# A change to a kernel

A Trainium2 kernel in raw Bass. Each change is traced through the code before it is run; then its result is given, and at the end why.

## The inputs

From the reference program:

~~~python
D_MODEL = 1024
BATCH = 1
SEQ = 128
DEPTH = 2
DEC_BATCH = 1
DEC_SEQ = 1024
PAST_LEN = 128
GRID_W = 64
HEAD_DIM = 64
ATT_HEADS = 8
ATT_KV_HEADS = 2
ATT_GROUP = ATT_HEADS // ATT_KV_HEADS
ATT_WIDTH = ATT_HEADS * HEAD_DIM
KV_WIDTH = ATT_KV_HEADS * HEAD_DIM
M_HEADS = 4
M_DIM = 64
M_WIDTH = M_HEADS * M_DIM
G_GROUPS = 4
G_WIDTH = D_MODEL - ATT_WIDTH - M_WIDTH
CHUNK = 128
Q_BLOCK = 128
D_FF = 4 * D_MODEL
ROPE_BASE = 10000.0
EPS = 1e-6
DEEPNORM_ALPHA = (2 * DEPTH) ** 0.25
DEEPNORM_BETA = (8 * DEPTH) ** -0.25
PROJ_SIZES = (ATT_WIDTH, KV_WIDTH, KV_WIDTH, M_WIDTH, M_WIDTH, M_WIDTH, M_WIDTH, 4 * M_HEADS, G_WIDTH, G_WIDTH)
PROJ_WIDTH = ATT_WIDTH + 2 * KV_WIDTH + 4 * M_WIDTH + 4 * M_HEADS + 2 * G_WIDTH
kernel_name = "hybrid_diffusion_prefix_step"
_drawn_inputs = setup_inputs
def setup_inputs(seed: int = 0) -> dict:
    key = jax.random.key(seed)
    ks = jax.random.split(key, 32)
    nrm = lambda k, shape, s: jax.random.normal(k, shape, jnp.float32) * s
    D = D_MODEL
    gate_off = jnp.array([0.0, 3.0, 0.0, 3.0], jnp.float32)[None, :, None]
    return {
        "x_prompt": nrm(ks[0], (BATCH, SEQ, D), 1.0),
        "x_sample": nrm(ks[1], (DEC_BATCH, DEC_SEQ, D), 1.0),
        "c": nrm(ks[2], (DEC_BATCH, D), 1.0),
        "cache_attn_k": nrm(ks[3], (DEC_BATCH, DEPTH, PAST_LEN, ATT_KV_HEADS, HEAD_DIM), 1.0),
        "cache_attn_v": nrm(ks[4], (DEC_BATCH, DEPTH, PAST_LEN, ATT_KV_HEADS, HEAD_DIM), 1.0),
        "state_mlstm_C": nrm(ks[5], (DEC_BATCH, DEPTH, 2, M_HEADS, M_DIM, M_DIM), 0.1),
        "state_mlstm_n": nrm(ks[6], (DEC_BATCH, DEPTH, 2, M_HEADS, M_DIM), 0.1),
        "state_mlstm_m": nrm(ks[7], (DEC_BATCH, DEPTH, 2, M_HEADS), 0.5),
        "c_ctx": nrm(ks[8], (D,), 1.0),
        "w_mod": nrm(ks[9], (DEPTH, D, 6 * D), 0.5 * D ** -0.5),
        "b_mod": nrm(ks[10], (DEPTH, 6 * D), 0.1),
        "w_in": nrm(ks[11], (DEPTH, D, PROJ_WIDTH), D ** -0.5),
        "q_norm_g": 1.0 + nrm(ks[12], (DEPTH, HEAD_DIM), 0.1),
        "k_norm_g": 1.0 + nrm(ks[13], (DEPTH, HEAD_DIM), 0.1),
        "mlstm_gate_b": gate_off + nrm(ks[14], (DEPTH, 4, M_HEADS), 0.3),
        "gmlp_ln_g": 1.0 + nrm(ks[15], (DEPTH, G_WIDTH), 0.1),
        "gmlp_ln_b": nrm(ks[16], (DEPTH, G_WIDTH), 0.02),
        "gmlp_ws": nrm(ks[17], (DEPTH, G_GROUPS, CHUNK, CHUNK), CHUNK ** -0.5),
        "gmlp_bs": 1.0 + nrm(ks[18], (DEPTH, G_GROUPS, CHUNK), 0.1),
        "w_out": nrm(ks[19], (DEPTH, D, D), DEEPNORM_BETA * D ** -0.5),
        "ln1_g": 1.0 + nrm(ks[20], (DEPTH, D), 0.1),
        "ln1_b": nrm(ks[21], (DEPTH, D), 0.02),
        "w_ff1": nrm(ks[22], (DEPTH, D, D_FF), D ** -0.5),
        "w_ff2": nrm(ks[23], (DEPTH, D_FF, D), DEEPNORM_BETA * D_FF ** -0.5),
        "ln2_g": 1.0 + nrm(ks[24], (DEPTH, D), 0.1),
        "ln2_b": nrm(ks[25], (DEPTH, D), 0.02),
    }
def setup_inputs(seed=0):
    import zlib
    import numpy as np
    out = dict(_drawn_inputs(seed))
    spreads = {}
    factors = {'cache_attn_k': 8.0,
     'cache_attn_v': 8.0,
     'state_mlstm_C': 8.0,
     'state_mlstm_n': 8.0,
     'state_mlstm_m': 8.0,
     'q_norm_g': 8.0,
     'gmlp_ln_g': 3.964,
     'gmlp_ln_b': 8.0,
     'gmlp_bs': 4.636}
    for name, (base, spread) in spreads.items():
        noise = np.random.default_rng([zlib.crc32(name.encode()), seed]).standard_normal(out[name].shape)
        drawn = base * np.exp(spread * noise) if base else spread * noise
        out[name] = jnp.asarray(drawn.astype(out[name].dtype))
    for name, factor in factors.items():
        out[name] = (out[name] * factor).astype(out[name].dtype)
    return out
~~~

## The kernel

This version passes the check below. Parts that the changes do not touch are left out, as marked.

~~~python
from contextlib import ExitStack
import numpy as np
import concourse.bass as bass
from concourse import mybir
ALU = mybir.AluOpType
ACT = mybir.ActivationFunctionType
AX = mybir.AxisListType
F32 = mybir.dt.float32
F32R = mybir.dt.float32r
P = 128
D = 1024
KT = D // P
SEQ = 128
DEC_SEQ = 1024
NS = DEC_SEQ // P
NT = NS + 1
TOK = NT * P
GRP = 3 * P
NL = 2
HD = 64
HQ, HKV = 8, 2
HG = HQ // HKV
MH = 4
FF = 4 * D
HC = 4 * P
NFF = FF // HC
W = 512
EPS = 1e-6
# ... lines 29 to 35 stand in the diff
G_IN, G_OUT, G_FF = 5, 2, 2 * NFF
GROUPS = G_IN + G_OUT + G_FF
RAW = 4
# ... lines 39 to 49 left out
START = 8
# ... lines 51 to 77 left out
C_ID, C_MF, C_MB, C_BM, C_SEL, C_SELP = 0, 128, 256, 384, 514, 514 + 8
# ... lines 79 to 125 left out
def build(nc, x_in, cond, w_mod, m_slots, b_mod, b_cols, w_slots, consts, rope, cache_k, cache_v, state0, row_in,
# ... lines 127 to 131 left out
    with ExitStack() as ctx:
        a_w = 16512
        a_b = a_w + (2 * SLOTS + RAW) * W * 4
        a_z = a_b + NT * ZW * 4
# ... lines 136 to 138 left out
        def region(start, end):
            free = [start]
            def place(name, shape, dt=F32, rows=P):
                t = nc.alloc_sbuf_tensor_at(name, [rows, *shape], dt, offset=free[0])
                free[0] += (int(np.prod(shape)) * 4 + 31) // 32 * 32
                assert free[0] <= end, (name, free[0] - end)
                return t
            return place
# ... lines 147 to 169 left out
        lnb2 = put("lnb2", [2, D])
# ... lines 171 to 179 left out
        gate2 = put("gate2", [2, D])
        lcol2 = put("lcol2", [2, KT])
        put = region(a_z, a_z + NT * W * 4)
        for m in (1, 2):
            f_hi[m], f_lo[m] = put(f"f_hi{m}", [TOK], F32R), put(f"f_lo{m}", [TOK], F32R)
        for m, o in enumerate((a_z + NT * W * 4, a_z, a_z + 2 * TOK * 4)):
            f_sq[m] = region(o + TOK * 4, o + 2 * TOK * 4)(f"f_sq{m}", [TOK])
        put = region(a_a, a_m)
        hi_f, lo_f = put("hi_f", [KT, TOK]), put("lo_f", [KT, TOK])
        put = region(a_a, a_m)
        put = region(a_a, a_m)
        hi = put("hi", [KT, TOK], F32R)
        lo = put("lo", [KT, TOK], F32R)
        put = region(a_z, a_a)
        r_r = put("r_r", [TOK], rows=ROWS)
# ... lines 195 to 200 stand in the diff
        wt = put("wt", [2, MH, P])
        wt2 = put("wt2", [2, MH, P])
        gt = region(a_z + 11456, a_wt2)("gt", [3, P])
        vext = put("vext", [MH, VE])
        kT = put("kT", [2, P])
        qbd = put("qbd", [2, 2, P])
        a_hn = a_wt2 + 2 * MH * P * 4 + 1056 + 1024 + 2048
        hn = put("hn", [2, MH, VE])
        hh = put("hh", [2, MH, HD])
        stg = put("stg", [2, W])
        selc = put("selc", [2 * MH])
        selr = put("selr", [2 * MH], F32R)
        mrow = put("mrow", [5, NT], rows=ROWS)
        dec = put("dec", [8, 2, 2])
        den = put("den", [2, 2, MH])
        wst = put("wst", [4, P])
        glnb = put("glnb", [2, 256])
        bst = put("bst", [4])
        gk = put("gk", [HD])
        put = region(a_hn, a_hn + 2080)
        selp = put("selp", [4, P])
        put = region(a_hn, a_hn + 4128)
        ktmp = put("ktmp", [5, HKV, HD])
# ... lines 224 to 240 left out
        ident = put("ident", [P])
# ... lines 242 to 258 left out
        lcol = put("lcol", [2, KT])
# ... lines 260 to 287 left out
        ps = ctx.enter_context(nc.psum_tensor("ps", [P, 8, 512], F32))
# ... lines 289 to 302 left out
        S = dict((n, sem(n)) for n in names)
        w_ld = [sem(f"w_ld{j}") for j in range(RAW)]
        x_ld = [sem(f"x_ld{j}") for j in range(3)]
        mod_w_ld = [sem(f"mod_w_ld{j}") for j in range(NCH)]
        y_st = [sem(f"y_st{j}") for j in range(3)]
        X_BANKS = ((3, 4), (5, 7))
        N_BANKS = ((0, 1), (2, 6))
        T_BANKS = ((4, 5), (6, 7))
        G_BANK, FIRST_BANK = (2, 5), (0, 3)
        def x_half(t, n):
            o = t * ZW + n * (ZW - W)
            return xr[:, o:o + W]
        def x_halves(n):
            return xr[:, 0:NT * ZW].rearrange("p (t c) -> p t c", c=ZW)[:, :, n * (ZW - W):n * (ZW - W) + W]
        def x_row(t):
            return xr[:, t * ZW:t * ZW + 2 * (ZW - W)].rearrange("p (a b) -> p a b", a=2)[:, :, 0:W]
        def key_rows(n):
            return slice(HD, P) if n % 2 and n < NT else slice(0, HD)
# ... lines 321 to 327 stand in the diff
            return xrr[:].rearrange("p (t c) -> p t c", c=ZW)[:, t0:t1, W:W + P]
        def hidden_lo(m, t0, t1):
            if m < 3:
                return f_lo[m][:, t0 * P:t1 * P].rearrange("p (a b) -> p a b", b=P)
            return xrr[:].rearrange("p (t c) -> p t c", c=ZW)[:, t0:t1, W + P:W + 2 * P]
        def hidden_sq(m, t0, t1):
            if m < 3:
                return f_sq[m][:, t0 * P:t1 * P].rearrange("p (a b) -> p a b", b=P)
            return xr[:, 0:NT * ZW].rearrange("p (t c) -> p t c", c=ZW)[:, t0:t1, W + P:W + 2 * P]
# ... lines 337 to 340 left out
        def w_row(ap, k):
            return ap[:, k].rearrange("p (a b) -> p a b", b=W)
        def own(eng):
            eng.sem_inc(S["passed"], 1)
# ... lines 345 to 355 left out
        def walk(eng, L, step, between=None, ahead=None):
# ... lines 357 to 383 left out
        def split_hi(act, L, g, prev, js=range(SLOTS)):
            for j in js:
                act.wait_ge(w_ld[j % RAW], landed("w", slot(L, g, j)))
                if prev and j < SLOTS - 1:
                    act.wait_ge(S["w_used"], START + (SLOTS - 1) * (L * GROUPS + g - 1) + j + 1)
                elif prev:
                    act.wait_ge(*prev)
                act.copy(w_hi[:, j, :], w_raw[:, j % RAW, :]).then_inc(S["w_hi_done"], 1)
        def split_lo(dve, L, g, js=range(SLOTS)):
            for j in js:
                dve.wait_ge(S["w_hi_done"], slot(L, g, j) + 1)
                dve.tensor_tensor(w_lo[:, j, :], w_raw[:, j % RAW, :], w_hi[:, j, :].bitcast(F32),
                                  ALU.subtract).then_inc(S["w_lo_done"], 1)
# ... lines 397 to 405 left out
        def _(sp):
            sp.dma_start(ident[:], consts[:, C_ID:C_ID + P]).then_inc(S["const_ld"], 16)
            sp.dma_start(maskt[:].rearrange("p a b -> p (a b)"), consts[:, C_MF:C_MF + 2 * P]).then_inc(S["const_ld"], 16)
# ... lines 409 to 415 left out
            for i, (kind, n) in enumerate(RING):
# ... lines 417 to 431 left out
                sp.dma_start(w_raw[:, i % RAW, :], src).then_inc(w_ld[i % RAW], 16)
        @block.gpsimd
        def _(pool):
# ... lines 435 to 447 left out
            def gates_out(m):
                l, c = m // (3 * NCH), m % NCH
                pool.wait_ge(S["mod_row"], m + 1)
                own(pool)
# ... lines 452 to 456 left out
            def deviation(n, t, first):
                r = rs[:, t:t + 1]
                pool.wait_ge(S["ln_sq"], n + 1)
                pool.tensor_scalar(r, r, 1.0 / D, EPS, ALU.mult, ALU.add)
                pool.drain()
                ins = pool.tensor_tensor(r, r, half[:, 0:1], ALU.pow)
                if first:
                    pool.drain()
# ... lines 465 to 488 stand in the diff
                pool.memset(vext[:], 1.0).then_inc(S["ml_zero"], 1)
# ... lines 490 to 494 left out
                own(pool)
                pool.dma_start(cs[:, 0], state0[L]).then_inc(S["cs_ld"], 16)
                pool.memset(cs[:, 9], 0.0).then_inc(S["ml_zero"], 1)
                def spill(s_, src, dst):
                    own(pool)
                    pool.dma_start(dst, src).then_inc(S["sp_out1" if s_ % 2 else "sp_out0"], 16)
                def states_out(d, h):
# ... lines 502 to 504 left out
                    if h == MH - 1:
                        pool.dma_start(m_out[L, d], mrow[32 * d:32 * d + MH, 3, NS:NT]).then_inc(S["st_out"], 16)
                for t in range(NT):
                    pool.wait_ge(S["kv_in"], NT * L + t + 1)
                    power(ss[:, t, HQ:HQ + HKV + 1]).then_inc(S["kv_rs"], 1)
# ... lines 510 to 520 left out
                for t in range(NT):
# ... lines 522 to 528 left out
                    if t == 2:
                        pool.wait_ge(S["m_num"], START + NT * L + 5)
                        pool.wait_ge(S["kv_out"], 32 * L + 32)
# ... lines 532 to 544 stand in the diff
                        pool.wait_ge(S["sp_out0"], 16 * (NT * L + 7))
                        pool.wait_ge(S["sp_out1"], 16 * (NT * L + 6))
                        own(pool)
                        pool.dma_start(zq[:, 0:4], zq_dram[0:4].rearrange("t p d -> p t d")).then_inc(S["zq_ld"], 16)
                        pool.dma_start(gq[:], qk_g[L]).then_inc(S["at_ld"], 16)
# ... lines 550 to 553 left out
                pool.tensor_copy(kst2[HD:P].rearrange("p a (b c) -> p (a b) c", c=P), spread(ones[HD:P], HKV * 10)).then_inc(S["k_ones"], 1)
                def residual_in():
                    if L:
                        for j in range(3):
                            pool.wait_ge(y_st[j], 16 * 3 * L)
                    pool.dma_start(x_halves(0), (y_out if L else x_in).rearrange("t p d -> p t d")[:, :, 0:W]).then_inc(S["xa_ld"], 16)
                    pool.wait_ge(S["mod_st"], stored(L))
                    for g in range(2):
                        for n in range(2):
                            pool.dma_start(gate[:, g, n * W:(n + 1) * W],
                                           gate_dram[L, 0, n, g].partition_broadcast(P)).then_inc(S["xa_ld"], 16)
# ... lines 565 to 597 left out
                pool.dma_start(x_halves(1), xin[:, :, W:D]).then_inc(S["xb_ld"], 16)
                for k in range(2):
                    pool.dma_start(lnb[:, k], ln_gb[L, k].partition_broadcast(P)).then_inc(S["xb_ld"], 16)
                for t in range(NT):
                    deviation(2 * NT * L + t, t, True)
                own(pool)
                pool.dma_start(lcol2[:], ln_cols[L][:, 2:4]).then_inc(S["lc2_ld"], 16)
                for g in range(2):
                    for n in range(2):
                        pool.dma_start(gate2[:, g, n * W:(n + 1) * W],
                                       gate_dram[L, 1, n, g].partition_broadcast(P)).then_inc(S["g2_ld"], 16)
                pool.wait_ge(S["xr_done"], NT * (L + 1))
                if L == 0:
                    pool.dma_start(rcon[:], row_in[1]).then_inc(S["row_ld"], 16)
                    pool.wait_ge(S["sc_st"], 16)
                    own(pool)
                    pool.dma_start(bcol[:].rearrange("p a b -> p (a b)"), b_cols).then_inc(S["bcol_ld"], 16)
                    pool.dma_start(scb[:].rearrange("p d c -> p (d c)"), sc_dram.partition_broadcast(P)).then_inc(S["scb_ld"], 16)
                    pool.wait_ge(S["gate_rows"], 1)
                    own(pool)
# ... lines 618 to 625 stand in the diff
                    pool.dma_start(y_out[t].rearrange("p (a b) -> p a b", b=W), x_row(t)).then_inc(y_st[t // 3], 16)
                for t in range(NT + 1):
                    if t < NT:
# ... lines 629 to 636 stand in the diff
        def _(act):
            for n in ("z_done", "ex_done", "r_done", "m_w", "o_cp", "sm_cp"):
# ... lines 639 to 641 left out
            act.copy(idr[:], ident[:])
            act.copy(mkr[:], maskt[:]).then_inc(S["mk_done"], 1)
            def hi_of(t, src, count):
                act.wait_ge(S["hf_done"], START + count + 1)
                act.copy(hi[:, :, bass.ds(t * P, P)], src.rearrange("p (k c) -> p k c", c=P)).then_inc(S["hi_done"], 1)
# ... lines 647 to 650 left out
            def modulated_next(L, t):
                n, u = 2 * NT * (L + 1) + t, t % 2
                act.wait_ge(S["xT_ps"], n + 1)
                for kt in range(KT // 2, KT):
                    act.activation(lo_row(t)[:, kt], ps[:, N_BANKS[u][1], (kt % 4) * P:(kt % 4 + 1) * P], ACT.Identity,
                                   bias=mixed(0, kt, int(t < NS)), scale=mixed(1, kt, int(t < NS)))
                act.drain()
                act.wait_ge(S["hf_done"], START + n + 1)
                act.copy(hi[:, :, t * P:(t + 1) * P], lo_row(t)).then_inc(S["hi_done"], 1)
            def modulated(L, t):
                n, u = 2 * NT * L + NT + t, t % 2
                act.wait_ge(S["xT_ps"], n + 1)
# ... lines 663 to 668 left out
            def z_tile(L, c, t, dst, src):
                act.wait_ge(S["z_ps"], START + 45 * L + 9 * c + t + 1)
                act.copy(dst, src).then_inc(S["z_done"], 1)
            def values_m(L, n, done):
                act.copy(vexts[n % 2][:, :, 0:HD], z[:, n, ZVM:ZVM + 256].rearrange("p (h e) -> p h e", e=HD)).then_inc(S[done], 1)
# ... lines 674 to 691 left out
            def weights(L, n, d):
# ... lines 693 to 697 left out
                else:
                    act.wait_ge(S["m_fin"], START + N - 1)
                    act.activation(ogs[n % 2][:], z[:, n, ZOM:ZOM + 256], ACT.Exp, scale=-1.0).then_inc(S["m_og"], 1)
# ... lines 701 to 705 left out
            for L in range(NL):
                def modulated_first(t):
                    u = t % 3
                    act.wait_ge(S["xT_ps"], t + 1)
# ... lines 710 to 715 left out
                if not L:
                    split_hi(act, 0, 0, None, range(RAW))
                    act.wait_ge(S["mod_col"], NCH)
                    modulated_first(0)
                    split_hi(act, 0, 0, None, range(RAW, SLOTS))
                    modulated_first(1)
                    modulated_first(2)
                def gate_rows(g):
                    if g == 2:
                        act.wait_ge(S["ml_ld"], 32 * L + 32)
# ... lines 726 to 732 stand in the diff
                                   bias=rcon[:, 1:2]).then_inc(S["gr_done"], 1)
                def turn(c, js=range(SLOTS)):
                    split_hi(act, L, c + 1, (S["z_ps"], START + 45 * L + 9 * c + 9), js)
# ... lines 736 to 743 stand in the diff
                        act.wait_ge(S["gt_zero"], 1)
                    if t > 2:
                        act.wait_ge(S["gt_tp"], NT * L + t - 2)
                    four = lambda ap, n: ap.rearrange("p (a b c) -> p a b c", a=2, b=2, c=n)[:, :, :, 0:MH]
                    act.copy(four(gt[:, t % 3], 32), four(ps[:, bank, 256:256 + 4 * MH], MH)).then_inc(S["gt_done"], 1)
                    z_tile(L, 0, t, z[:, t, ZUG:ZUG + 256], ps[:, bank, 0:256])
# ... lines 750 to 756 left out
                    act.drain()
                    act.activation(r_b[:], r_b[:], ACT.Ln, bias=1.0).then_inc(S["act_row"], 1)
# ... lines 759 to 764 stand in the diff
                        log_rows()
                    if t == 4:
# ... lines 767 to 770 left out
                        act.activation(r_d[:], r_d[:], ACT.Exp, scale=-1.0)
                        act.activation(mrow[:, 4], mrow[:, 4], ACT.Exp).then_inc(S["act_row"], 1)
# ... lines 773 to 779 stand in the diff
                    if s_ == NT - 1:
# ... lines 781 to 790 left out
                    z_tile(L, 3 + s_ // NT, t, stg[:, s_ % 2], ps[:, bank, :])
# ... lines 792 to 854 left out
                def normal1(t, n_=0):
                    act.wait_ge(S["ln_rstd"], 2 * NT * L + n_ + t + 1)
                    act.activation(x_row(t), x_row(t), ACT.Identity, bias=nbias[:, t:t + 1], scale=rs[:, t:t + 1]).then_inc(S["xn_done"], 1)
# ... lines 858 to 868 left out
                def hidden(i, b):
# ... lines 870 to 873 left out
                    act.activation(f, ps[:, b % 3, 0:GRP].rearrange("p (a b) -> p a b", b=P), ACT.Relu).then_inc(S["r_done"], 1)
# ... lines 875 to 881 left out
                def chunk(i):
# ... lines 883 to 887 left out
                    split_hi(act, L, 2 * i + 8, (S["h_ps"], START + 12 * (NFF * L + i) + 12), range(RAW, SLOTS))
                    hidden(i, 11)
                for i in range(NFF - 1):
                    chunk(i)
                    split_hi(act, L, 2 * i + 9, (S["f_ps"], START + 18 * (NFF * L + i) + 18))
                if L < NL - 1:
                    act.wait_ge(S["gate_tp"], 1)
                    act.wait_ge(S["mod_st"], stored(0))
                    own(act)
                    act.copy(modr[0:32, :], ps[0:32, 6, 0:P]).then_inc(S["gate_rows"], 1)
                chunk(NFF - 1)
                def squares2(t):
                    n = 2 * NT * L + NT + t
                    squares(n, t, x_row(t).rearrange("p a (b c) -> p a b c", c=P),
# ... lines 902 to 919 stand in the diff
        def _(dve):
            dve.memset(modr[:], 0.0)
            for n in ("hf_done", "u_done", "m_qk", "m_sw", "m_fin", "k_lo",
                      "mx_done", "oy_done", "q_lo_done", "y_lo", "xr_half", "flo_done", "f_acc"):
# ... lines 924 to 963 left out
            def modulate1(L, t):
                n, u = 2 * NT * L + t, t % 3
                dve.wait_ge(S["xT_ps"], n + 1)
# ... lines 967 to 971 left out
            def low(n, t, src):
                c = slice(t * P, (t + 1) * P)
                dve.wait_ge(S["hi_done"], n + 1)
                dve.tensor_tensor(lo[:, :, c], src.rearrange("p (k c) -> p k c", c=P),
                                  hi[:, :, c].bitcast(F32), ALU.subtract).then_inc(S["h_done"], 1)
            def b2(ap, n):
                return ap.unsqueeze(len(ap.shape)).broadcast_to([*ap.shape, n])
            def negated_mean(t, a, b):
                dve.drain()
                dve.tensor_scalar(nmean[:, t:t + 1], a, b, -1.0 / D, ALU.add, ALU.mult).then_inc(S["ln_mu"], 1)
            def normal(n, t, x, weights, done):
                dve.wait_ge(S["ln_sq"], n + 1)
                dve.scalar_tensor_tensor(x, x, nmean[:, t:t + 1], w_row(weights, 0), ALU.add, ALU.mult)
                dve.drain()
                dve.wait_ge(S["ln_rstd"], n + 1)
                dve.scalar_tensor_tensor(x, x, rs[:, t:t + 1], w_row(weights, 1), ALU.mult, ALU.add).then_inc(done, 1)
            def modulate2(L, t):
                n, u = 2 * NT * L + NT + t, t % 2
                dve.wait_ge(S["xT_ps"], n + 1)
                dve.wait_ge(S["h_done"], START + n - 1)
                for kt in range(KT // 2):
# ... lines 993 to 998 stand in the diff
                    modulate1(L, t)
                    if t:
                        low(2 * NT * L + t - 1, t - 1, hf[:, (t - 1) % 3])
                    else:
                        split_lo(dve, 0, 0, range(RAW, SLOTS))
# ... lines 1004 to 1009 left out
                def modulation(c, part):
                    for i in Z_CHUNKS.get(c, ())[part:part + 1] if L == 0 else ():
                        mod_rows(NCH + i, 3)
# ... lines 1013 to 1018 stand in the diff
                dve.memset(r_d[:], 0.0)
# ... lines 1020 to 1026 left out
                F, Bk = slice(0, MH), slice(32, 32 + MH)
# ... lines 1028 to 1120 left out
                def keys_normed(t):
                    k, v = stg[:, t % 2, 0:P].rearrange("p (a b) -> p a b", b=HD), stg[:, t % 2, 2 * P:W]
                    if t == 0:
                        dve.wait_ge(S["gm_ld"], 64 * L + 64)
# ... lines 1125 to 1129 left out
                    dve.tensor_tensor(k, k, spread(gk[:], HKV), ALU.mult).then_inc(S["gm_vn"], 1)
# ... lines 1131 to 1145 left out
                def keys_turned(t0, t1):
                    m_ = t1 - t0
                    k = z[:, t0:t1, 0:P].rearrange("p a (b c) -> p a b c", c=HD)
                    for v in range(HKV):
# ... lines 1150 to 1159 stand in the diff
                def weighted(n, between=None):
                    N = NT * L + n
# ... lines 1162 to 1224 left out
                for s_ in range(2 * NT):
# ... lines 1226 to 1235 left out
                    if s_ == 14:
                        dve.wait_ge(S["kva_ld"], 48 * (L + 1))
                        keys_turned(0, 5)
                    if s_ == 16:
                        dve.wait_ge(S["kvb_ld"], 32 * (L + 1))
# ... lines 1241 to 1277 left out
                def queries(t, g, parts=range(3)):
# ... lines 1279 to 1286 left out
                    elif 2 in parts:
                        dve.tensor_copy(qd[:, o:o + HG], qn[:, 0:HG * HD].rearrange("p (a b) -> p a b", b=HD).unsqueeze(2)
                                        .broadcast_to([P, HG, 2, HD])).then_inc(S["qd_done"], 1)
# ... lines 1290 to 1353 left out
                walk(dve, L, step, lambda js: split_lo(dve, L, 5, js), lambda: dve.wait_ge(S["zq_rest"], 16 * L + 16))
# ... lines 1355 to 1398 left out
                def weighted1(t):
                    dve.wait_ge(S["xT_ps"], 2 * NT * L + NT + t + 1)
                    dve.scalar_tensor_tensor(x_row(t), x_row(t), ALPHA, w_row(lnb, 0), ALU.mult, ALU.mult)
                    dve.drain()
                    dve.scalar_tensor_tensor(x_row(t), w_row(lnb, 1), ALPHA, x_row(t), ALU.mult, ALU.add).then_inc(S["xr_done"], 1)
# ... lines 1404 to 1429 left out
                def summed(i, s_, by_halves):
                    n = 18 * (NFF * L + i) + s_
                    t, h_ = output_blocks(by_halves)[s_]
                    dve.wait_ge(S["f_ps"], START + n + 1)
                    if not i and not s_:
                        dve.wait_ge(S["g2_ld"], 64 * (L + 1))
                    a, f = x_half(t, h_), ps[:, 3 + s_ % 3, :]
                    dve.tensor_tensor(f, f, gate2[:, int(t < NS), h_ * W:(h_ + 1) * W], ALU.mult)
                    dve.drain()
                    if i < NFF - 1:
                        dve.tensor_tensor(a, a, f, ALU.add).then_inc(S["f_acc"], 1)
                    else:
                        dve.scalar_tensor_tensor(a, a, 1.0, f, ALU.mult, ALU.add, accum_out=mv[:, t, h_:h_ + 1]).then_inc(S["f_acc"], 1)
# ... lines 1443 to 1488 left out
                for i in range(NFF - 1):
# ... lines 1490 to 1493 left out
                    for b in range(14, 17):
                        summed(i, b, True)
                    split_lo(dve, L, 2 * i + 9, range(RAW, SLOTS))
                    summed(i, 17, True)
                    dve.drain()
                chunk(NFF - 1)
                def modulate_next(t):
                    n, u = 2 * NT * (L + 1) + t, t % 2
                    dve.wait_ge(S["xT_ps"], n + 1)
                    for kt in range(KT // 2):
                        ins = dve.tensor_scalar(lo_row(t)[:, kt], ps[:, N_BANKS[u][0], kt * P:(kt + 1) * P],
                                                mixed(1, kt, int(t < NS)), mixed(0, kt, int(t < NS)), ALU.mult, ALU.add)
                    ins.then_inc(S["hf_done"], 1)
                def low_next(t):
# ... lines 1508 to 1539 stand in the diff
                    modulate_next(7)
# ... lines 1541 to 1548 stand in the diff
            for n in ("mod_ps", "u_ps", "m_tp", "m_D", "m_S", "m_num", "z_ps", "f_ps", "h_ps", "o_out", "s_ps", "pv_done", "ot_ps", "w_used"):
                if n != "mod_ps":
# ... lines 1551 to 1553 left out
            own(pe)
            def mod_slots(m, ks, bank):
# ... lines 1556 to 1558 left out
                for k in ks:
# ... lines 1560 to 1562 left out
                    else:
                        n = m * KT + k
                        src = w_raw[:, AT["m", n] % RAW]
                        pe.wait_ge(w_ld[AT["m", n] % RAW], landed("m", n))
# ... lines 1567 to 1570 left out
            def mod_turn(m, bank, at=0):
# ... lines 1572 to 1575 left out
                pe.transpose(ps[:, bank, at:at + 98], modr[0:98, :], ident[0:98, 0:98]).then_inc(S["mod_tp"], 1)
# ... lines 1577 to 1579 left out
            def product(out, a_hi, a_lo, b_hi, b_lo, first, last, used=None):
# ... lines 1581 to 1584 left out
                return pe.matmul(out, a_lo, b_hi, start=False, stop=last)
            def dense(L, g, t, bank, cols_, wait_w, last_tile, done):
                out = ps[:, bank, 0:cols_]
                a = slice(t * P, (t + 1) * P)
                for k in range(KT):
                    if wait_w:
                        pe.wait_ge(S["w_lo_done"], slot(L, g, k) + 1)
# ... lines 1592 to 1597 stand in the diff
                        pe.wait_ge(x_ld[t // 3], 16)
                    if t == 1:
                        pe.wait_ge(S["mod_col"], NCH)
                    if t > 1:
                        pe.wait_ge(S["hi_done"], t - 1)
                    for k in range(KT):
                        mm = pe.transpose(ps[:, T_BANKS[t % 2][k // 4], (k % 4) * P:(k % 4 + 1) * P], acc[:, t, k * P:(k + 1) * P], ident[:])
                    mm.then_inc(S["xT_ps"], 1)
                def gates_row(t):
# ... lines 1607 to 1609 left out
                    pe.transpose(ps[:, G_BANK[L], t % 3 * P:(t % 3 + 1) * P], gt[:, t % 3], ident[:]).then_inc(S["gt_tp"], 1)
# ... lines 1611 to 1613 left out
                else:
                    pe.wait_ge(S["f_acc"], START + 18 * NFF * L)
# ... lines 1616 to 1631 left out
                def rows_T():
# ... lines 1633 to 1638 left out
                    pe.wait_ge(S["ml_ld"], 32 * L + 32)
# ... lines 1640 to 1687 left out
                def gmlp(t):
                    pe.wait_ge(S["gm_vn"], NT * L + t + 1)
                    pe.wait_ge(S["gm_done"], NT * L + t)
                    for g in range(4):
                        mm = pe.matmul(ps[:, 0, g * HD:(g + 1) * HD], wst[:, g], stg[:, t % 2, 2 * P + g * HD:2 * P + (g + 1) * HD],
                                       start=True, stop=True)
                    mm.then_inc(S["gm_ps"], 1)
                for c in range(G_IN):
                    for t in range(NT):
# ... lines 1697 to 1703 left out
                            pe.wait_ge(S["h_done"], START + 2 * NT * L + t + 1)
                        pe.wait_ge(S["z_done"], START + 45 * L + x - (1 if s_ < 1 or s_ > NT + 2 else 0))
# ... lines 1706 to 1711 stand in the diff
                            if t in (2, 4, 6):
                                mod_turn(NCH + t // 2 - 1, 3, GRP)
# ... lines 1714 to 1878 left out
                def x_turned(t):
                    pe.wait_ge(S["xn_done"], 2 * NT * L + t + 1)
                    pe.wait_ge(S["hi_done"], 2 * NT * L + NT + t - 1)
                    for k in range(KT):
                        mm = pe.transpose(ps[:, X_BANKS[t % 2][k // 4], (k % 4) * P:(k % 4 + 1) * P], x_half(t, k // 4)[:, (k % 4) * P:(k % 4 + 1) * P], ident[:])
                    mm.then_inc(S["xT_ps"], 1)
# ... lines 1885 to 1901 left out
                def first_product(i):
                    if not i:
                        pe.wait_ge(S["xr_half"], START + 18 * L + 18)
                    for j, (m, g, ks) in enumerate(hidden_blocks() if i else first_blocks()):
# ... lines 1906 to 1914 left out
                        if ks[0] == 0:
                            pe.wait_ge(S["r_done"], START + n - 2)
# ... lines 1917 to 1925 left out
                def second_product(i, by_halves):
                    order = output_blocks(by_halves)
                    for s_, (t, hf_) in enumerate(order):
                        n = 18 * (NFF * L + i) + s_
                        if s_ in (0, 6, 12):
                            pe.wait_ge(S["flo_done"], START + 12 * (NFF * L + i) + 10 + s_ // 6)
                        pe.wait_ge(S["f_acc"], START + n - 2)
# ... lines 1933 to 1940 left out
                                         m == 0, m == 3, S["w_used"] if freed else None)
# ... lines 1942 to 1954 stand in the diff
                    pe.transpose(ps[0:32, 6, 0:P], gcol[:].rearrange("p j g c -> p (j g c)"), ident[:]).then_inc(S["gate_tp"], 1)
                for i in range(NFF):
                    if i == NFF - 1 and L < NL - 1:
                        gates_turned()
                    first_product(i)
# ... lines 1960 to 1966 stand in the diff
def layout(x_prompt, x_sample, c, cache_attn_k, cache_attn_v, state_mlstm_C, state_mlstm_n, state_mlstm_m,
# ... lines 1968 to 1972 left out
    out["x_in"] = np.concatenate([a["x_sample"].reshape(NS, P, D), a["x_prompt"].reshape(1, P, D)])
    out["cond"] = np.stack([a["c_ctx"].reshape(KT, P), a["c"].reshape(KT, P)], -1).transpose(1, 0, 2)
    wm = a["w_mod"].reshape(NL, KT, P, 12, NCH, P)[:, :, :, np.array(HALVES)].transpose(0, 3, 5, 1, 2, 4, 6)
# ... lines 1976 to 2022 left out
    def rows(v):
# ... lines 2024 to 2046 left out
~~~

## The check

Each version is built for the chip and then run in the instruction-level simulator with its race detector on. The run must end, and the outputs must be finite and agree with the reference within bounds. A version can fail by a data race, a semaphore race, a deadlock, NaN or inf, wrong values, a read of memory that it has not written, or a refusal by the build. The simulator fills memory that was never written with NaN and refuses most reads of bytes that still belong to an earlier tile.

## Change 1, to the kernel above

~~~diff
--- before.py
+++ after.py
@@ -29,7 +29,7 @@
 M_SCALE = HD ** -0.5
 ALPHA = (2 * NL) ** 0.25
 NEG = -1e30
-ZQM, ZKM, ZVM, ZOM, ZUG = 0, 256, 512, 768, 1024
+ZQM, ZKM, ZUG, ZVM, ZOM = 0, 256, 512, 768, 1024
 ZW = 1280
 ZQ, ZK, ZV = 0, 0, 128
 SLOTS = 8
@@ -195,6 +195,7 @@
         r_d = put("r_d", [TOK], rows=ROWS)
         r_b = put("r_b", [TOK], rows=ROWS)
         r_m = put("r_m", [TOK], rows=ROWS)
+        lnb0 = region(a_z, a_z + 2 * D * 4)("lnb0", [2, D])
         put = region(a_z, a_a)
         cs = put("cs", [NSLOT, 2, 2, VE])
         a_wt2 = a_z + 11456 + 2 * MH * P * 4
@@ -321,7 +322,7 @@
         def keys_of(t):
             return z[:, t, 0:P] if t < NS else z[:, 0, 2 * P:3 * P]
         def rope_of(t, which):
-            return z[:, t, W + which * HD:W + (which + 1) * HD]
+            return z[:, t, ZVM + which * HD:ZVM + (which + 1) * HD]
         def hidden_hi(m, t0, t1):
             if m < 3:
                 return f_hi[m][:, t0 * P:t1 * P].rearrange("p (a b) -> p a b", b=P)
@@ -465,24 +466,21 @@
                     ins = pool.tensor_tensor(nbias[:, t:t + 1], r, nmean[:, t:t + 1], ALU.mult)
                 ins.then_inc(S["ln_rstd"], 1)
             for L in range(NL):
+                def constants_in(l):
+                    pool.dma_start(selc[:], consts[:, C_SEL:C_SEL + 2 * MH]).then_inc(S["ml_ld"], 16)
+                    pool.dma_start(selp[:], consts[:, C_SELP:C_SELP + 4 * P].rearrange("p (a b) -> p a b", b=P)).then_inc(S["ml_ld"], 16)
+                    pool.dma_start(wst[:], ws_t[l]).then_inc(S["gm_ld"], 16)
+                    pool.dma_start(bst[:], bs_t[l]).then_inc(S["gm_ld"], 16)
+                    pool.dma_start(glnb[:], gln[l]).then_inc(S["gm_ld"], 16)
+                    pool.dma_start(gk[:], qk_g[l][:, 1]).then_inc(S["gm_ld"], 16)
+                    pool.dma_start(lcol[:], ln_cols[l][:, 0:2]).then_inc(S["lc_ld"], 16)
                 if not L:
                     pool.dma_start(rcon[:], row_in[0]).then_inc(S["row_ld"], 16)
                     pool.wait_ge(S["mod_ps"], NCH * KT)
                     pool.drain()
                     own(pool)
-                else:
-                    pool.wait_ge(S["f_acc"], START + 18 * NFF * L)
-                    pool.wait_ge(S["xT_ps"], 2 * NT * L + NT)
-                    own(pool)
-                if not L:
                     pool.memset(gt[:], 0.0).then_inc(S["gt_zero"], 1)
-                pool.dma_start(selc[:], consts[:, C_SEL:C_SEL + 2 * MH]).then_inc(S["ml_ld"], 16)
-                pool.dma_start(selp[:], consts[:, C_SELP:C_SELP + 4 * P].rearrange("p (a b) -> p a b", b=P)).then_inc(S["ml_ld"], 16)
-                pool.dma_start(wst[:], ws_t[L]).then_inc(S["gm_ld"], 16)
-                pool.dma_start(bst[:], bs_t[L]).then_inc(S["gm_ld"], 16)
-                pool.dma_start(glnb[:], gln[L]).then_inc(S["gm_ld"], 16)
-                pool.dma_start(gk[:], qk_g[L][:, 1]).then_inc(S["gm_ld"], 16)
-                pool.dma_start(lcol[:], ln_cols[L][:, 0:2]).then_inc(S["lc_ld"], 16)
+                    constants_in(0)
                 if L == 0:
                     pool.tensor_scalar(one_r[:], ones[:], 1.0 / HD, None, ALU.mult)
                 pool.memset(qbd[:], 0.0).then_inc(S["ml_zero"], 1)
@@ -532,13 +530,13 @@
                         own(pool)
                         pool.dma_start(z[:, 0:5, 0:2 * P], zk_dram[0:5].rearrange("t p d -> p t d")).then_inc(S["kva_ld"], 16)
                         pool.dma_start(z[:, 0, 2 * P:4 * P], zk_dram[NS]).then_inc(S["kva_ld"], 16)
-                        pool.dma_start(z[:, 0:5, W:W + 2 * HD], rope[:, 0:5].rearrange("p t a b -> p t (a b)")).then_inc(S["kva_ld"], 16)
+                        pool.dma_start(z[:, 0:5, ZVM:ZVM + 2 * HD], rope[:, 0:5].rearrange("p t a b -> p t (a b)")).then_inc(S["kva_ld"], 16)
                     if t == 6:
                         pool.wait_ge(S["m_tp"], START + NT * L + NS)
                         pool.wait_ge(S["m_st"], NT * L + NS)
                         own(pool)
                         pool.dma_start(z[:, 5:NS, 0:2 * P], zk_dram[5:NS].rearrange("t p d -> p t d")).then_inc(S["kvb_ld"], 16)
-                        pool.dma_start(z[:, 5:NS, W:W + 2 * HD], rope[:, 5:NS].rearrange("p t a b -> p t (a b)")).then_inc(S["kvb_ld"], 16)
+                        pool.dma_start(z[:, 5:NS, ZVM:ZVM + 2 * HD], rope[:, 5:NS].rearrange("p t a b -> p t (a b)")).then_inc(S["kvb_ld"], 16)
                     if t == NS - 1:
                         pool.wait_ge(S["m_num"], START + NT * L + NS)
                         pool.wait_ge(S["m_fin"], START + NT * L + NS)
@@ -618,8 +616,11 @@
                     pool.dma_start(gate_dram[1].rearrange("k n g (c p) -> (k n g c) p", p=P), modr[0:32, :]).then_inc(S["mod_st"], 16)
                     pool.wait_ge(S["mod_used"], (CHUNKS - M_ROWS) * 4)
                 own(pool)
-                for k in range(2):
-                    pool.dma_start(lnb2[:, k], ln_gb[L, 2 + k].partition_broadcast(P)).then_inc(S["ln_ld"], 16)
+                def weights_in(rows):
+                    for k in range(2):
+                        pool.dma_start(rows[:, k], ln_gb[L, 2 + k].partition_broadcast(P)).then_inc(S["ln_ld"], 16)
+                if L == NL - 1:
+                    weights_in(lnb2)
                 def store2(t):
                     pool.wait_ge(S["y_rdy"], NT * L + t + 1)
                     own(pool)
@@ -629,8 +630,16 @@
                         deviation(2 * NT * L + NT + t, t, L < NL - 1)
                     if t > 0 and L == NL - 1:
                         store2(t - 1)
-                for t in range(NT) if L < NL - 1 else ():
-                    store2(t)
+                if L < NL - 1:
+                    pool.wait_ge(S["f_ps"], START + 18 * NFF * (L + 1))
+                    own(pool)
+                    weights_in(lnb0)
+                    pool.wait_ge(S["f_acc"], START + 18 * NFF * (L + 1))
+                    pool.wait_ge(S["xT_ps"], 2 * NT * (L + 1) + NT)
+                    own(pool)
+                    constants_in(L + 1)
+                    for t in range(NT):
+                        store2(t)
             for j in range(3):
                 pool.wait_ge(y_st[j], 16 * 3 * NL)
         @block.scalar
@@ -726,7 +735,6 @@
                         act.copy(selr[:], selc[:])
                     if g == 0:
                         act.wait_ge(S["row_ld"], 16 * L + 16)
-                        act.wait_ge(S["y_rdy"], NT * L)
                     act.wait_ge(S["gt_tp"], NT * L + 3 * g + 3)
                     act.activation(ri[:, g * GRP:(g + 1) * GRP], ps[0:ROWS, G_BANK[L], 0:GRP], ACT.Identity, bias=rcon[:, 0:1])
                     act.activation(rf[:, g * GRP:(g + 1) * GRP], ps[64:64 + ROWS, G_BANK[L], 0:GRP], ACT.Identity,
@@ -736,8 +744,6 @@
                 for t in range(NT):
                     if t == NT - 1:
                         turn(0)
-                    if L and t % 3 == 0:
-                        act.wait_ge(y_st[t // 3], 16 * 3 * L)
                     bank = FIRST_BANK[L] + t % 2
                     act.wait_ge(S["z_ps"], START + 45 * L + t + 1)
                     if not L and t == 0:
@@ -759,6 +765,8 @@
                 for t in range(NT):
                     if t == NT - 1:
                         turn(1)
+                    if L and t % 3 == 0:
+                        act.wait_ge(y_st[t // 3], 16 * 3 * L)
                     z_tile(L, 1, t, z[:, t, 0:W], ps[:, (1 + t) % 2, :])
                     if t == 0:
                         gate_rows(2)
@@ -773,7 +781,7 @@
                 for t in range(NT):
                     if t == NT - 1:
                         turn(2)
-                    z_tile(L, 2, t, z[:, t, W:2 * W], ps[:, t % 2, :])
+                    z_tile(L, 2, t, z[:, t, ZVM:ZVM + W], ps[:, t % 2, :])
                     states_v(L, t)
                 for s_ in range(2 * NT):
                     t = s_ % NT
@@ -902,18 +910,22 @@
                             hi_f[:, :, t * P:(t + 1) * P].rearrange("p (a b) c -> p a b c", b=4))
                 if L < NL - 1:
                     act.wait_ge(S["mc_done"], 2 * L + 2)
+                last_f = (S["f_ps"], START + 18 * NFF * (L + 1))
                 for t in range(NT):
+                    if L < NL - 1 and t == NT - 1:
+                        split_hi(act, L, 2 * NFF + 7, last_f, range(RAW))
+                        normal1(t - 1, NT)
+                        modulated_next(L, 5)
                     squares2(t)
-                    if L < NL - 1:
+                    if L < NL - 1 and t < NT - 1:
                         if t:
                             normal1(t - 1, NT)
                         if t >= 3:
                             modulated_next(L, t - 3)
                 if L < NL - 1:
-                    split_hi(act, L, 2 * NFF + 7, (S["f_ps"], START + 18 * NFF * (L + 1)), range(RAW))
+                    modulated_next(L, 6)
+                    split_hi(act, L, 2 * NFF + 7, last_f, range(RAW, SLOTS))
                     normal1(NT - 1, NT)
-                    modulated_next(L, 6)
-                    split_hi(act, L, 2 * NFF + 7, (S["f_ps"], START + 18 * NFF * (L + 1)), range(RAW, SLOTS))
                     modulated_next(L, 7)
                     modulated_next(L, 8)
         @block.vector
@@ -993,6 +1005,13 @@
                     ins = dve.tensor_scalar(hf2[:, u, kt * P:(kt + 1) * P], ps[:, X_BANKS[u][0], kt * P:(kt + 1) * P],
                                             mixed(1, kt, int(t < NS)), mixed(0, kt, int(t < NS)), ALU.mult, ALU.add)
                 ins.then_inc(S["hf_done"], 1)
+            def rows_weighted(t):
+                if t == 0:
+                    dve.wait_ge(S["ln_ld"], 32)
+                dve.wait_ge(S["xT_ps"], 2 * NT + t + 1)
+                dve.tensor_tensor(x_row(t), x_row(t), w_row(lnb0, 0), ALU.mult)
+                dve.drain()
+                dve.tensor_tensor(x_row(t), x_row(t), w_row(lnb0, 1), ALU.add).then_inc(S["y_rdy"], 1)
             for L in range(NL):
                 dve.drain()
                 for t in range(NT) if not L else ():
@@ -1013,6 +1032,9 @@
                         if kind_of(NCH + i) < 2:
                             mod_columns(NCH + i, 2)
                 split_lo(dve, L, 1)
+                for t in range(6, NT) if L else ():
+                    rows_weighted(t)
+                dve.drain()
                 dve.wait_ge(S["gr_done"], 3 * L + 3)
                 dve.scalar_tensor_tensor(r_b[:], rf[:], -1.0, rf[:], ALU.mult, ALU.max).then_inc(S["abs_row"], 1)
                 dve.memset(r_r[:], 1.0)
@@ -1150,10 +1172,10 @@
                         for r in range(2):
                             h_ = slice(r * HD // 2, (r + 1) * HD // 2)
                             k4, d4, s4 = (ap[:, :, h_].rearrange("p a (b c) -> p a b c", b=2)
-                                          for ap in (k[:, :, v], ktmp[:, 0:m_, v], z[:, t0:t1, W + HD:W + 2 * HD]))
+                                          for ap in (k[:, :, v], ktmp[:, 0:m_, v], z[:, t0:t1, ZVM + HD:ZVM + 2 * HD]))
                             dve.tensor_tensor(d4, k4[:, :, ::-1, :], s4, ALU.mult)
                     dve.drain()
-                    dve.tensor_tensor(k, k, z[:, t0:t1, W:W + HD].unsqueeze(2).broadcast_to([P, m_, HKV, HD]), ALU.mult)
+                    dve.tensor_tensor(k, k, z[:, t0:t1, ZVM:ZVM + HD].unsqueeze(2).broadcast_to([P, m_, HKV, HD]), ALU.mult)
                     dve.drain()
                     dve.tensor_tensor(k, k, ktmp[:, 0:m_], ALU.add).then_inc(S["kd_done"], 1)
                     dve.drain()
@@ -1508,32 +1530,28 @@
                     dve.wait_ge(S["hi_done"], 2 * NT * (L + 1) + t + 1)
                     dve.tensor_tensor(lo[:, :, t * P:(t + 1) * P], lo_row(t), hi[:, :, t * P:(t + 1) * P].bitcast(F32),
                                       ALU.subtract).then_inc(S["h_done"], 1)
-                def weighted2(t):
-                    dve.wait_ge(S["xT_ps"], 2 * NT * (L + 1) + t + 1)
-                    dve.tensor_tensor(x_row(t), x_row(t), w_row(lnb2, 0), ALU.mult)
-                    dve.drain()
-                    dve.tensor_tensor(x_row(t), x_row(t), w_row(lnb2, 1), ALU.add).then_inc(S["y_rdy"], 1)
                 last = L == NL - 1
                 if not last:
                     dve.drain()
                     mixed_columns(lcol2, "lc2_ld", 0)
-                dve.wait_ge(S["ln_ld"], 32 * (L + 1))
+                if last:
+                    dve.wait_ge(S["ln_ld"], 32 * (L + 1))
                 for t in range(NT):
-                    for n in range(2):
-                        summed(NFF - 1, 2 * t + n, False)
+                    summed(NFF - 1, 2 * t, False)
+                    if not last and t == NT - 1:
+                        split_lo(dve, L, 2 * NFF + 7, range(RAW))
+                    summed(NFF - 1, 2 * t + 1, False)
                     negated_mean(t, mv[:, t, 0:1], mv[:, t, 1:2])
                     if last and t:
                         normal(2 * NT * L + NT + t - 1, t - 1, x_row(t - 1), lnb2, S["y_rdy"])
                     if not last and t >= 4:
                         low_next(t - 4)
-                        weighted2(t - 4)
                     if not last and t >= 3:
                         modulate_next(t - 3)
                 if last:
                     normal(2 * NT * L + NT + NS, NS, x_row(NS), lnb2, S["y_rdy"])
                 else:
                     low_next(5)
-                    split_lo(dve, L, 2 * NFF + 7, range(RAW))
                     modulate_next(6)
                     split_lo(dve, L, 2 * NFF + 7, range(RAW, SLOTS))
                     low_next(6)
@@ -1541,8 +1559,8 @@
                     low_next(7)
                     modulate_next(8)
                     low_next(8)
-                    for t in range(5, NT):
-                        weighted2(t)
+                    for t in range(6):
+                        rows_weighted(t)
                     dve.drain()
         @block.tensor
         def _(pe):
@@ -1592,6 +1610,13 @@
                     mm = product(out, hi[:, k, a], lo[:, k, a], w_hi[:, k, 0:cols_], w_lo[:, k, 0:cols_],
                                  k == 0, k == KT - 1, S["w_used"] if last_tile and k else None)
                 mm.then_inc(done, 1)
+            def next_turned(t):
+                pe.wait_ge(S["xn_done"], NT + t + 1)
+                pe.wait_ge(S["r_done"], START + 12 * NFF)
+                pe.wait_ge(S["hi_done"], 2 * NT + t - 1)
+                for k in range(KT):
+                    mm = pe.transpose(ps[:, N_BANKS[t % 2][k // 4], (k % 4) * P:(k % 4 + 1) * P], x_half(t, k // 4)[:, (k % 4) * P:(k % 4 + 1) * P], ident[:])
+                mm.then_inc(S["xT_ps"], 1)
             for L in range(NL):
                 def first_turned(t):
                     if t % 3 == 0:
@@ -1706,6 +1731,8 @@
                         if s_ == NT + 2:
                             pe.wait_ge(S["gm_done"], NT * (L + 1))
                         dense(L, c, t, bank, W if c else 256 + 4 * MH, t == 0, t == NT - 1, S["z_ps"])
+                        if L and x == 1:
+                            next_turned(8)
                         if 1 <= x <= NT:
                             gates_row(x - 1)
                         if not (L or c):
@@ -1942,13 +1969,6 @@
                         mm.then_inc(S["f_ps"], 1)
                         if not by_halves and L < NL - 1 and t >= 2 and hf_:
                             next_turned(t - 2)
-                def next_turned(t):
-                    pe.wait_ge(S["xn_done"], 2 * NT * L + NT + t + 1)
-                    pe.wait_ge(S["r_done"], START + 12 * NFF * (L + 1))
-                    pe.wait_ge(S["hi_done"], 2 * NT * (L + 1) + t - 1)
-                    for k in range(KT):
-                        mm = pe.transpose(ps[:, N_BANKS[t % 2][k // 4], (k % 4) * P:(k % 4 + 1) * P], x_half(t, k // 4)[:, (k % 4) * P:(k % 4 + 1) * P], ident[:])
-                    mm.then_inc(S["xT_ps"], 1)
                 def gates_turned():
                     pe.wait_ge(S["mod_gate"], NCH)
                     own(pe)
@@ -1960,7 +1980,6 @@
                     second_product(i, i < NFF - 1)
                 if L < NL - 1:
                     next_turned(7)
-                    next_turned(8)
 _INS = ["x_in", "cond", "w_mod", "m_slots", "b_mod", "b_cols", "w_slots", "consts", "rope", "cache_k", "cache_v", "state0", "row_in",
         "qk_g", "gln", "ws_t", "bs_t", "ln_gb", "ln_cols"]
 _OUTS = [(NT, P, D), (NL, P, P), (NL, P, P), (NL, 2, MH, HD, HD), (NL, 2, MH, HD, 1), (NL, 2, MH, 1)]
~~~

### Trace

1. The diff, in order.
 - z columns: ZUG moves to 512, ZVM to 768, ZOM to 1024.
 - New `lnb0` of 8192 bytes at `a_z`.
 - `rope_of`, the kva/kvb rope loads and `keys_turned` go from W to ZVM.
 - Pool: the layer-1 constants move into `constants_in`, issued at the end of layer 0. Layer 0 loads its LN2 rows into `lnb0`, layer 1 into `lnb2`.
 - ACT: the `y_rdy` wait in `gate_rows(0)` goes, the `y_st` wait moves from chunk 0 to chunk 1, chunk 2 writes ZVM, and the tail's `split_hi`/`normal1`/`modulated_next` are reordered.
 - DVE: `weighted2` becomes `rows_weighted`, tiles 0..5 at the end of layer 0 and 6..8 in layer 1. `split_lo` moves before `summed(17)`.
 - PE: `next_turned(8)` moves into layer 1 after the dense of x == 1 (banks 0, 1).

2. Columns. `x_row(t)` covers t*1280 + 0:512 and 768:1280, so 512:768 is the gap. Chunk 0 of layer 1 now writes `z[:, t, ZUG:ZUG + 256]` = 512:768. Does that hit x rows still being weighted or stored? They are disjoint. The gap's earlier contents, `hidden_hi(3)`/`hidden_lo(3)`, are read by the second product, earlier on PE; MATMULs complete in program order and ACT waits for `z_ps`. Chunk 1 writes 0:512 after `y_st[t // 3]` reaches 48, asked at t = 0, 3, 6. Chunk 2 writes 768:1280, later on the same ACT queue.

3. `lnb0` bytes: a_z+0..8192. Neighbours there include f_hi1 (0..4608), f_lo1 or f_sq1 (4608..9216), r_r, r_d and cs. The load follows `pool.wait_ge(S["f_ps"], START + 18 * NFF * (L + 1))`, so all hidden operands are consumed; PE waited on `flo_done` before them, which covers the DVE reads of f_sq. `gt` starts at a_z+11456, clear of it.

 In layer 1 `dve.memset(r_r[:], 1.0)` follows `rows_weighted(6..8)` and a drain on the same engine. The cs load follows store2(8) on Pool, which needs `y_rdy` 9. First read: `dve.wait_ge(S["ln_ld"], 32)`, both DMAs at 16 each; layer 1's loads raise it to 64 much later, so 32 has only one meaning.

4. The removed `y_rdy` wait in `gate_rows(0)`. Could ri/rf overlap memory that `rows_weighted(6..8)` still reads? It reads x rows and `lnb0`. The printed group at `a_z` begins with r_r and does not hold ri or rf; their allocation is left out. The old wait protected a reader of `lnb2`, which layer 0 no longer reads. Nothing printed makes ri touch a_z..a_z+8192.

5. Constants before the stores. `constants_in(1)` comes after f_acc of 18*8 blocks and `xT_ps` 27. Previously the same two waits stood after all the stores, so `y_rdy` 9 was implied too. What can still run includes modulation of tiles 7 and 8, `low_next` and `rows_weighted`. By the printed sizes a_hn is a_z+23776, so selp is there and selc is near a_z+32000. `lnb0` ends at 8192, hi/lo start at a_a, and gate2's last reads are covered by f_acc. The counts ml_ld 64 and gm_ld 128 still match the waiters.

6. Tail by hand, for a cycle.
 - ACT at t = 8 runs `split_hi` 0..3, needing w_used from PE block 16 or 17. Block 17 needs f_acc of 15 blocks; DVE has given 16 or will without ACT's t = 8.
 - Between them PE runs `next_turned(5)` after block 15: xn_done NT+6 and hi_done 22 (tile 3), both ACT's t = 6.
 - DVE: `summed(16)`, `split_lo(0..3)` after w_hi_done, `summed(17)`. ACT's `split_hi` needs none of the latter.
 - Then ACT `normal1(7)`, `modulated_next(5)` (DVE's `modulate_next(5)` after `summed(17)`), `squares2(8)`, `modulated_next(6)`, `split_hi` 4..7, `normal1(8)`.
 - DVE: `low_next(5)`, `modulate_next(6)`, `split_lo` 4..7, `low_next(6)`. Each waits on an earlier ACT item, so no loop forms.

7. `next_turned(8)` in layer 1. Can PE reach it without tile 8? Dense x = 0 and 1 need w_lo of slots 0..7, h_done of tiles 0 and 1, and `z_done` at START+45+x-1 if s_ < 1. The definition of s_ is left out; ACT and DVE use s_ from chunk 3 on, and `s_ == NT + 2` with gm_done fits x-27. Then x = 1 asks for START+45, all of layer 0. Had s_ been x, x = 1 would need tile 0's z copy, behind ACT's `modulated_next(8)`, and hang; the GMLP's use of bank 0 from chunk 3 speaks against that reading.

 Banks: dense uses 3 and 4, gates 5, the transpose 0 and 1. Tile 6's reads of 0 and 1 are over at hi_done 25, since the ACT copy follows hf_done and its own reads. Chunk 1's use of banks 0 and 1 comes after dense t = 8, which waits for h_done of tile 8. The Trainium skill's PSUM page says two engines on one bank and quadrant collide; these waits separate them.

8. Stores and rows. `rows_weighted(6..8)` waits xT_ps 25..27, and `normal1` is ordered before through PE. `y_rdy` runs 6, then 9. ACT's chunk 1 at t = 6 waits for y_st[2], tiles 6..8; DVE reaches them after `split_lo(dve, L, 1)`, which needs only ACT's `turn(0)` in chunk 0. `gate_rows(2)` is at t = 0 of chunk 1, needing y_st[0] alone (tiles 0..2). The chain ends.

9. Rope. Formerly 512:640, in the gap; now 768:896, inside `x_halves(1)`. Is rope still read by `queries` when Pool loads `x_halves(1)`? The waits before that DMA are in lines left out. It sits after the separate `residual_in`, beside the `lnb` loads and just before LN1's `deviation`, a place late in the output phase. The rope load itself keeps its order: it overwrites vm after m_num START+NT*L+5, and vm moved with it. No printed line shows the early load, and none closes it fully.

10. Weighing. Deadlock and bank sharing close on printed waits. The riskiest new access is the rope inside the second residual half, a possible data race whose waits are left out; next is `lnb0` over f_hi1/f_lo1, closed by the `f_ps` wait. The forecast is a pass, with a data race as the main alternative.

Verdict before the run: it passes the check (chance of passing: 69 in 100).

### Result

The version passed the check. It also gave the right result on a Trainium2 chip.

## Why change 1 passed

A near version failed with a data race:

~~~text
RaceCondition: Single-core race (core 0)
WRITE(r_r_84) without proper synchronization with prior op READ(lnb0_88) which is DVE instruction #1825, but this WRITE is only synchronized with DVE instructions through #1824.
Prior Instruction I-9482 : DVE TensorTensor out=[dt.float32@xr_60_set+10240:[[11776, 128], [768, 2], [1, 512]]] in=[dt.float32@xr_60_set+10240:[[11776, 128], [768, 2], [1, 512]], dt.float32@lnb0_88_set+1024:[[2048, 128], [1, 1024]]] op=AluOpType.add  update:S[y_rdy]++1
Current Instruction I-9485 : DVE Memset out=[dt.float32@r_r_84_set:[[1152, 36], [1, 1152]]] mode=Const constant=1065353216 
~~~

From that version to this one:

~~~diff
--- before.py
+++ after.py
@@ -1035,4 +1035,5 @@
                 for t in range(6, NT) if L else ():
                     rows_weighted(t)
+                dve.drain()
                 dve.wait_ge(S["gr_done"], 3 * L + 3)
                 dve.scalar_tensor_tensor(r_b[:], rf[:], -1.0, rf[:], ALU.mult, ALU.max).then_inc(S["abs_row"], 1)
~~~

The change is most fragile where `lnb0` and `r_r` share the address `a_z`. `lnb0` is `[2, D]`, so its second row holds floats 1024 to 2047. `r_r` is 1152 floats on 36 partitions. Floats 1024 to 1151 belong to both.

In layer 1, `rows_weighted(8)` ends with the add that reads `w_row(lnb0, 1)`, and `dve.memset(r_r[:], 1.0)` soon follows on DVE. The `dve.drain()` after the loop, ahead of the `gr_done` wait, orders them.

The near version lacks only that drain. Its message names the pair: I-9482, the add reading `lnb0_88_set+1024` (DVE #1825), and I-9485, the memset of `r_r_84_set`. The drain inside `rows_weighted` stands before the add, which fits ordering "only … through #1824". The add increments `y_rdy`, but no printed DVE line before the memset waits on it, and the `gr_done` wait does not cover the add.

The deciding rule comes from the message: DVE program order alone does not order a read before a later overlapping write. Same-engine waits are often required. Whether the chip would go wrong without the drain was not run.

The trace in hindsight. The forecast was right. Step 3 decided it: it set `lnb0` over `r_r` and named "a drain on the same engine" before the memset, the one line that the near version lacks. Step 10 ranked the rope and the hidden operands as riskier and did not name this pair.



The recounts hold: `y_rdy` 9, `hi_done` 22 and 25, `xT_ps` 25 to 27, `ml_ld` 64, `gm_ld` 128.

Step 4 (the place of `ri` and `rf`, what the old wait protected), step 6 (when `w_used` is freed), step 7 (the meaning of `s_`) and step 9 (the waits before `x_halves(1)`) rested on left-out lines. The pass settles these doubts for the simulator; the chip run shows only a right result.

To carry over. When a new buffer is laid over existing ones, compare the byte ranges, and look for a drain or wait between its last read and the next overlapping write even when both are on DVE. A drain ahead of that last read does not cover it.
